# A change to a kernel

A Trainium2 kernel in raw Bass. Each change is traced through the code before it is run; then its result is given, and at the end why.

## The inputs

From the reference program:

~~~python
D_MODEL = 1024
BATCH = 1
SEQ = 256
DEPTH = 2
DEC_BATCH = 8
DEC_SEQ = 8
PAST_LEN = 2048
PAGE_SIZE = 128
N_EVEN = (DEPTH + 1) // 2
N_ODD = DEPTH // 2
RET_HEADS = 4
RET_DK = D_MODEL // 8
RET_DV = D_MODEL // 8
ML_HEADS = 4
ML_DK = D_MODEL // 8
ML_DV = D_MODEL // 8
ML_CONV = 4
HG_HEADS = 8
HG_DK = D_MODEL // 8
HG_DV = D_MODEL // 8
D_FF = 2816
N_EXPERTS = 8
TOP_K = 2
D_FF_EXPERT = 2816
RET_CHUNK = 128
ML_CHUNK = 128
HG_CHUNK = 16
ROPE_BASE = 10000.0
EPS = 1e-6
FORGET_BIAS_LO = 3.0
FORGET_BIAS_HI = 6.0
RET_W = RET_HEADS * RET_DV
ML_W = ML_HEADS * ML_DV
HG_W = HG_HEADS * HG_DV
AB_SPLITS = (RET_HEADS * RET_DK, RET_HEADS * RET_DK, RET_W, RET_W,
             ML_HEADS * ML_DK, ML_HEADS * ML_DK, ML_W, ML_W, ML_HEADS, ML_HEADS)
AB_IN = sum(AB_SPLITS)
C_SPLITS = (HG_HEADS * HG_DK, HG_HEADS * HG_DK, HG_W, HG_W)
C_IN = sum(C_SPLITS)
kernel_name = 'hybrid_retnet_mlstm_hgrn2_moe_step'
~~~

The reference program's inputs, by name, type and shape:

~~~text
x_prompt: float32 [1, 256, 1024]
x_sample: float32 [8, 8, 1024]
state_ret: float32 [1, 8, 4, 128, 128]
state_mlstm_c: float32 [1, 8, 4, 128, 128]
state_mlstm_n: float32 [1, 8, 4, 128]
state_mlstm_m: float32 [1, 8, 4]
state_conv: float32 [1, 8, 3, 1024]
state_hgrn: float32 [1, 8, 8, 128, 128]
ln_mix: float32 [2, 1024]
ln_ffn: float32 [2, 1024]
ln_final: float32 [1024]
w_in_ab: float32 [1, 1024, 4104]
b_gates_ab: float32 [1, 8]
conv_w_ab: float32 [1, 4, 1024]
conv_b_ab: float32 [1, 1024]
ret_gn: float32 [1, 512]
ml_gn: float32 [1, 512]
w_out_ab: float32 [1, 1024, 1024]
w_in_c: float32 [1, 1024, 4096]
hg_lower: float32 [2, 1024]
hg_gn: float32 [1, 1024]
w_out_c: float32 [1, 1024, 1024]
w_ffn_gate: float32 [1, 1024, 2816]
w_ffn_up: float32 [1, 1024, 2816]
w_ffn_down: float32 [1, 2816, 1024]
w_router: float32 [1, 1024, 8]
b_router: float32 [1, 8]
w_moe_gate: float32 [1, 8, 1024, 2816]
w_moe_up: float32 [1, 8, 1024, 2816]
w_moe_down: float32 [1, 8, 2816, 1024]
~~~

## The kernel

This version passes the check below. Parts that the changes do not touch are left out, as marked.

~~~python
import math
from contextlib import ExitStack
import numpy as np
import concourse.bass as bass
from concourse import mybir
F32 = mybir.dt.float32
I32 = mybir.dt.int32
F32R = mybir.dt.float32r
ALU = mybir.AluOpType
ACT = mybir.ActivationFunctionType
AX = mybir.AxisListType
P = 128
D = 1024
KD = D // P
TP = 256
NB, TS = 8, 8
SMP = NB * TS
NT = TP + SMP
BLK = [(0, 128), (128, 128), (256, 64)]
H4 = 4
HG = 8
DH = 128
# ... lines 23 to 38 left out
CHW = [1024, 1024, 768]
NCH = 3
NUNIT = 35
SLOT_OF = [int(s) for s in "01230123012301230123012301230120312"]
# ... lines 43 to 51 left out
AB_STEPS = [(w.rstrip("0123456789"), int("0" + w.lstrip("abcdefghijklmnopqrstuvwxyz_"))) for w in """
    rq x0 x1 x2 x3 x4 x5 x6 x7 carry gates rk rope0 rope1 columns rv score0 score1 mq0 mq1 along weigh0 mq2 along weigh1 conv0 center0 conv1
    silu0 mq3 state0 wh wl wh state1 conv2 wl score2 conv3 silu1 mk0 mk1 silu2 wh silu3 score3 weigh2 mk2
    along weigh3 silu4 wl state2 conv4 mv0 conv5 mk3 state3 conv6 wh silu5 shift4 wh mv1 wl silu6 mv2 mv3
    conv7 center1 silu7 wl mv4 score4 mv5 mo0 weigh4 wh shift5 wl mo1 state4 score5 wh center2 wl mo2
    finish4 weigh5 finish5 center3 center4 conv_out rg0 state5 center5 var0 root0 shift6 score6 mo3 weigh6
    mix0 mix1 wh mix2 gate0 wl rg1 shift7 finish6 score7 mix3 gate1 wh state6 mix4 mix5 wl center6 weigh7
    rg2 finish7 gate2 rg3 center7 gate3 h4 h5 state7 h0 h1 h2 h3
""".split()]
AB_HIGH = [u for name, u in AB_STEPS if name == "h"]
C_GROUP = {"f": 2, "q": 0, "g": 6}
C_STEPS = [(w.rstrip("0123456789"), int("0" + w.lstrip("abcdefghijklmnopqrstuvwxyz_"))) for w in """
    f0 wh wl wh ms f1 forget0 f2 wh f3 ln0 wl forget1 forget2 forget3 q0 q1 wh wl scan0 q2 q3 f4 xa0 da1 f5 xa1
    pa0 wh wl la0 da2 la1 pa1 xa2 wl da3 pa2 xa3 rt f6 la2 f7 wh pa3 da4 da5 xa4 la3 la4 xa5 pa4 forget4 wl da6
    q4 forget5 sig1 pa5 forget6 la5 q5 xa6 la6 wh pa6 forget7 ln1 da7 scan1 xa7 q6 q7 wl la7 pa7 silu1 end0
    xend0 kend0 v0 xb0 v1 pb0 wh db1 wh xb1 wl lb0 turn0 lb1 v2 la8 v3 db2 pb1 v4 wl wh xb2 wl out0 v5 v6 pb2
    lb2 db3 state0 turn1 v7 xb3 lb3 sq0 v8 wh pb3 out1 wl v9 turn2 db4 out2 sq1 db5 xb4 lb4 state1 v10 state2
    pb4 db6 xb5 g0 lb5 turn3 sq2 xb6 wh v11 pb5 out3 wh wl pb6 sq3 lb6 wl g1 db7 xb7 g2 pb7 g3 lb7 end1 state3
    xend1 wh g4 lb8 kend1 wh wl g5 turn4 turn5 silug0 out4 sq4 gate0 out5 sq5 wl gate1 state4 varc0 rootc0
    turn6 gate2 gate3 state5 turn7 g6 out6 sq6 silug1 mixc0 mixc1 mixc2 mixc3 h0 h1 h2 h3 out7 sq7 gate4 gate5
    mixc4 mixc5 h4 h5 varc1 rootc1 g7 state6 silug2 gate6 gate7 mixc6 h6 mixc7 h7 wh wl state7
""".split()]
CONST = {}
# ... lines 75 to 91 left out
def constants():
# ... lines 93 to 105 left out
    half = DH // 2
    inv = (10000.0 ** (-(np.arange(half, dtype=np.float32) / np.float32(half)).astype(np.float64))).astype(np.float32)
# ... lines 108 to 111 left out
    scale = DH ** -0.5
# ... lines 113 to 118 left out
    for h, g in enumerate(GAMMA):
        decay[:, h, :TP] = np.where(t >= s, g ** np.maximum(t - s, 0), 0) * scale
        decay[:SMP, h, TP:] = np.where(same, g ** np.maximum(t8 - s8, 0), 0) * scale
        qdec[:, h, :] = (g ** (np.arange(SMP) % TS + 1.0))[None, :] * scale
# ... lines 123 to 153 left out
def trunk_kernel(nc, A, O):
    with ExitStack() as ctx:
# ... lines 156 to 158 left out
        def S(name):
            if name not in sems:
                sems[name] = ctx.enter_context(nc.semaphore(name))
            return sems[name]
# ... lines 163 to 199 left out
        K = region(2560, KD, NT)
        G = region(5120, KD, NT)
        GC = region(18176, KD, NT)
        V = region(7680, 3, D)
# ... lines 204 to 217 left out
        CUM = region(5120, KD, NT)
        LV = [[region(18176 + (2 * s + i) * 4 * NT, 4, NT) for i in range(2)] for s in range(2)]
# ... lines 220 to 247 left out
        WH = [parts(f"w_hi_{i}", at, UNIT) for i, at in enumerate(SLOT_AT)]
        WL = [parts(f"w_lo_{i}", at + UNIT, UNIT) for i, at in enumerate(SLOT_AT)]
# ... lines 250 to 273 left out
        step = -1
# ... lines 275 to 278 left out
        SRC = small[:, 0:24].rearrange("p (c r h) -> p c r h", c=3, r=2)
# ... lines 280 to 282 left out
        LB = small[:, 128:136]
        OMLB = small[:, 136:144]
# ... lines 285 to 292 left out
        TOTAL = sb("TOTAL", [P, HG])
# ... lines 294 to 326 left out
        RTOK = sb("RTOK", [P, 3])
# ... lines 328 to 372 left out
        def after_empty(eng, name):
            kind, n = ticket[name]
            eng.wait_ge(emptied[kind], n + 1)
        L_FIRST, L_SAMPLE, L_SECOND = slice(0, P), slice(P, P + SMP), slice(P + SMP, NT)
# ... lines 377 to 380 left out
        def level_halves(L, X, j):
            m = 1 << j
            a, b = blocks(X[:, :, 0:P], j), blocks(X[:, :, P:TP], j)
            early, late = blocks(L[:, :, L_FIRST], j), blocks(L[:, :, L_SECOND], j)
# ... lines 385 to 389 left out
            else:
                both, out = blocks(X[:, :, P:NT], j), blocks(L[:, :, 0:P + SMP], j)
                firsts.append((out[:, :, :, 0:m], both[:, :, :, 0:m], both[:, :, :, m - 1:m]))
                s, out = blocks(X[:, :, TP:NT], j), blocks(L[:, :, L_SAMPLE], j)
# ... lines 394 to 397 left out
        def _(pe):
            mm = nc.tensor.matmul
            part = {"act": "act", "dve": "dve", "tile": "act"}
            def open_bank(kind, ahead=0):
                kind = part[kind]
                n = count[kind] + ahead
                b = bank_of(kind, n)
                if b.name in user_of:
                    before, m = user_of[b.name]
                    pe.wait_ge(emptied[before], m + 1)
                return b
            def close_bank(kind, ins, name):
                kind = part[kind]
                assert name not in ticket
                n = count[kind]
                ticket[name] = (kind, n)
                user_of[bank_of(kind, n).name] = (kind, n)
                count[kind] += 1
                ins.then_inc(filled[kind], 1)
# ... lines 417 to 420 left out
            def used_unit(key, kind, name):
                unit_read[place[key]] = (filled[ticket[name][0]], ticket[name][1] + 1)
# ... lines 423 to 426 left out
            def tile_parts(w, cols, src, kind, name, ks, ready=None):
                b = open_bank(kind)
                for k in range(ks):
# ... lines 430 to 433 left out
                    if k == ks - 1:
                        close_bank(kind, ins, name)
# ... lines 436 to 448 left out
            def token_tiles(w, src, key, tag):
                for i, (t0, tn) in enumerate(BLK):
                    b = open_bank("dve")
                    for k in range(KD):
                        ins = product3(b[0:tn, 0:256], [x[:, k, t0:t0 + tn] for x in src], [x[:, k, :] for x in w],
                                       k == 0, k == KD - 1)
                    close_bank("dve", ins, (tag, key[2], i))
# ... lines 456 to 468 stand in the diff
                unit_read[place[key]] = (S("half_used"), h + 1)
            def group_tiles(src, c, first):
                for half in range(2):
                    key = ("ab", c, half)
                    w = need_unit(*key)
                    for j in range(4):
                        b = open_bank("act", j if half == 0 else 0)
                        for q in range(4):
                            k = 4 * half + q
# ... lines 478 to 481 left out
                        if half == 1:
                            close_bank("act", ins, ("ab", c, j))
                        elif first and j == 0:
                            first_tiles(range(KD // 2, KD))
                    if half == 0:
                        ins.then_inc(S("half_used"), 1)
                        half_used(key)
                    else:
                        used_unit(key, "act", ("ab", c, 3))
            def group_tokens(src, c, tag):
                for half in range(2):
                    key = ("ab", c, half)
                    w = need_unit(*key)
                    for i, (t0, tn) in enumerate(BLK):
                        b = open_bank("dve", i if half == 0 else 0)
                        for q in range(4):
                            k = 4 * half + q
                            ins = product3(b[0:tn, :], [x[:, k, t0:t0 + tn] for x in src], [x[:, q, :] for x in w],
                                           k == 0, k == KD - 1)
                        if half == 1:
                            close_bank("dve", ins, (tag, i))
                    if half == 0:
                        ins.then_inc(S("half_used"), 1)
                        half_used(key)
                    else:
                        used_unit(key, "dve", (tag, 2))
            SUMMED = {"n1": 0, "n2": KD - 1, "n3": 2 * (KD - 1)}
            def mean_squares(tag):
                b = open_bank("act")
# ... lines 511 to 515 left out
                else:
                    pe.wait_ge(S("squares_summed"), SUMMED[tag] + KD - 1)
                    total = SQF[tag][:, 0, :]
                    if tag == "n2":
# ... lines 520 to 523 left out
                close_bank("act", ins, (tag, "ms"))
            def token_roots(tag):
                pe.wait_ge(S(tag + "_scale"), 1)
                b = open_bank("act")
                for i, (t0, tn) in enumerate(BLK):
                    ins = mm(b[0:tn, i:i + 1], rsq[0:1, t0:t0 + tn], ones[0:1, 0:1], start=True, stop=True)
                close_bank("act", ins, (tag, "rt"))
            def center(u):
# ... lines 532 to 535 left out
                b = open_bank("act")
                ins = mm(b[:, 0:NT], C("center"), OR[:, u, :], start=True, stop=True)
                close_bank("act", ins, ("cen", u))
            def head_variances(tag, g):
                b = open_bank("act")
# ... lines 541 to 547 left out
                close_bank("act", ins, (tag, "var", g))
            def head_scale(tag, u):
                g = 0 if u in HEADS[0] else 1
                pe.wait_ge(S(tag + "_scales"), g + 1)
                b = open_bank("dve" if g == 0 else "act")
# ... lines 553 to 782 left out
            for m in range(KD):
                b = open_bank("dve")
                for half in range(2):
                    w = need_unit("fd", m, half)
                    for q in range(FT // 2):
                        k = FT // 2 * half + q
# ... lines 789 to 792 left out
                    if half == 0:
                        ins.then_inc(S("fd_half_used"), 1)
                        unit_read[place[("fd", m, 0)]] = (S("fd_half_used"), m + 1)
                close_bank("dve", ins, ("fd", m))
                used_unit(("fd", m, 1), "dve", ("fd", m))
            HC = (HH, HL_C)
            def same_scores(s):
                pe.wait_ge(S("hgrn_k"), 4 * s + 4)
# ... lines 801 to 804 left out
                for h in range(4 * s, 4 * s + 4, 2):
                    b = open_bank("dve")
                    for j in range(2):
                        for i in range(2):
                            at = slice(i * P, (i + 1) * P)
                            ins = mm(b[:, (2 * j + i) * P:(2 * j + i + 1) * P], K[:, h + j, at], Q[:, h + j, at],
                                     start=True, stop=True)
                    close_bank("dve", ins, ("diag", h))
                b = open_bank("dve")
                for h in range(4):
                    ins = mm(b[0:SMP, h * SMP:(h + 1) * SMP], K[:, 4 * s + h, TP:NT], Q[:, 4 * s + h, TP:NT],
                             start=True, stop=True)
                close_bank("dve", ins, ("diag", s, "s"))
            def level_scores(s, j):
                L = LV[s][j % 2]
                pe.wait_ge(S(f"level_mul{s}"), 8 - j)
                if j == 7:
                    b = open_bank("dve")
                    for h in range(4):
                        ins = mm(b[:, h * P:(h + 1) * P], L[:, h, L_FIRST], L[:, h, L_SECOND], start=True, stop=True)
                    close_bank("dve", ins, ("lv", s, j))
                    return
                b = open_bank("dve")
                for h in range(4):
                    ins = mm(b[:, h * P:(h + 1) * P], L[:, h, L_FIRST], L[:, h, L_SECOND],
                             start=True, stop=True)
                close_bank("dve", ins, ("lv", s, j, "p") if j < 3 else ("lv", s, j))
                if j < 3:
                    b = open_bank("dve")
                    for h in range(4):
                        ins = mm(b[0:SMP, h * SMP:(h + 1) * SMP], L[:, h, L_SAMPLE], L[:, h, L_SAMPLE], start=True, stop=True)
                    close_bank("dve", ins, ("lv", s, j))
            part.update(tile="tail_dve")
            for n, (name, u) in enumerate(C_STEPS):
                if name in C_GROUP:
# ... lines 840 to 842 left out
                    def tile_done(key=key, name=("c", name, u)):
                        if name[2] % 2:
                            used_unit(key, "dve", name)
# ... lines 846 to 855 left out
                elif name == "ms":
                    mean_squares("n2")
                elif name == "rt":
                    token_roots("n2")
                elif name == "v":
                    key = ("c", 4 + u // 6, u // 3 % 2)
                    token_block(need_unit(*key), HC, key, ("V", 1, u // 6), u % 3)
                elif name in ("la", "lb"):
                    if u == 0:
                        same_scores("ab".index(name[1]))
                    else:
                        level_scores("ab".index(name[1]), 8 - u)
                elif name == "turn":
                    pe.wait_ge(S("hgrn_kend"), u // 4 + 1)
# ... lines 870 to 875 stand in the diff
                    state_prompt(1, u)
                    piece_along(state_samples(1, u))
            projection_out("oc", (HH_O, HL_O), "hn1")
            pe.wait_ge(S("router_in"), 32)
            b = open_bank("dve")
# ... lines 881 to 887 left out
            close_bank("dve", ins, "logit_rows")
            token_roots("n3")
            pe.wait_ge(S("logits_ready"), 1)
            b = open_bank("dve")
            for i, (t0, tn) in enumerate(BLK):
                ins = nc.tensor.transpose(b[0:tn, i * NE:(i + 1) * NE], LGT[:, t0:t0 + tn], ident[0:NE, 0:NE])
            close_bank("dve", ins, "logits")
            for i, (t0, tn) in enumerate(BLK):
                for g in range(2):
                    b = open_bank("act")
                    for k in range(4):
                        ins = nc.tensor.transpose(b[0:tn, k * P:(k + 1) * P], U_R[:, 4 * g + k, t0:t0 + tn], ident)
                    close_bank("act", ins, ("hn", i, g))
            pe.wait_ge(S("chosen"), 1)
            b = open_bank("dve")
            for i, (t0, tn) in enumerate(BLK):
# ... lines 904 to 906 left out
            for i, (t0, tn) in enumerate(BLK):
                ins = mm(b[:, 3 * NE:4 * NE], ones[0:tn, :], SELM[0:tn, i, :], start=(i == 0), stop=(i == 2))
            close_bank("dve", ins, "ranks")
            after_empty(pe, "ranks")
            after_empty(pe, ("hn", 2, 1))
            def spread():
                for g in range(2):
                    for m in range(4):
                        at = slice((4 * g + m) * P, (4 * g + m + 1) * P)
                        ins = nc.tensor.transpose(banks[g][:, m * CAP:(m + 1) * CAP], XS[:, at], ident)
                    ins.then_inc(S("xg_full"), 1)
            def first_block():
                pe.wait_ge(S("first_slots"), 3)
                for g in range(2):
                    for m in range(4):
                        at = slice((4 * g + m) * P, (4 * g + m + 1) * P)
                        for i, (t0, tn) in enumerate(BLK):
# ... lines 924 to 930 left out
            def residual(i):
                t0, tn = BLK[i]
# ... lines 933 to 936 left out
            def expert_round(it, last):
                def gate_or_up(kind, c, q):
# ... lines 939 to 946 left out
                    wh, wl = [w[SLOT_OF[p]][:, 0:unit_size(p)].rearrange("p (k n) -> p k n", n=CHW[c]) for w in (WH, WL)]
                    for j in range(2):
                        k = 2 * q + j
                        for g, at in bank_columns(c):
                            out = banks[(0 if kind == "g" else 2) + g][:, 0:at.stop - at.start]
                            ins = product3(out, (XGH[:, k, :], XGL[:, k, :]), (wh[:, j, at], wl[:, j, at]),
# ... lines 953 to 960 left out
                def down(c, r):
# ... lines 962 to 967 left out
                    wh, wl = [w[SLOT_OF[p]][:, :].rearrange("p (j n) -> p j n", n=D) for w in (WH, WL)]
# ... lines 969 to 1005 left out
        def _(sp):
# ... lines 1007 to 1011 left out
            def load_dense(n):
                if n >= DSTAGE:
                    sp.wait_ge(S("dense_split"), n - DSTAGE + 1)
                key, c, half = plan[n]
# ... lines 1016 to 1025 left out
                elif key == "ab" and c in WIDE:
                    for k in range(4 * half, 4 * half + 4, 2):
                        src = w_ab[:, k:k + 2, c * 512:(c + 1) * 512]
                        sp.dma_start(v[:, k - 4 * half:k - 4 * half + 2, :], src).then_inc(sem, 16)
# ... lines 1030 to 1102 left out
        def _(act):
            tick = {"n": 0}
            act_step = S("act_step")
            def step(ins):
                tick["n"] += 1
                ins.then_inc(act_step, 1)
                return tick["n"]
            def take(name):
                after_fill(act, name)
                kind, n = ticket[name]
                assert kind in ("act", "tail_act")
                held["kind"] = kind
                return bank_of(kind, n)
            held = {"kind": "act"}
            def free(ins):
                ins.then_inc(emptied[held["kind"]], 1)
# ... lines 1119 to 1126 left out
            def split_dense():
# ... lines 1128 to 1133 left out
                fn(unit_flat(n, DWH), unit_flat(n, DST), ACT.Copy).then_inc(S("dense_hi"), 1)
            def high_of(tag, src, k, hi):
                act.wait_ge(S(tag + "_value"), k + 1)
                fn(hi[:, k, :], src[:, k, :], ACT.Copy).then_inc(S(tag + "_hi"), 1)
# ... lines 1138 to 1157 left out
            fn(RS[:, :], RS[:, :], ACT.Sqrt, scale=1.0 / D, bias=C("eps")).then_inc(S("token_roots"), 1)
            free(fn(prm[:, :], take("prm")[:, 0:NPRM], ACT.Copy))
            def first_high(k):
# ... lines 1161 to 1163 left out
                fn(HH[:, k, :], b[:, 0:NT], ACT.Copy, scale=prow("ln_mix", k)).then_inc(S("n0_hi"), 1)
# ... lines 1165 to 1173 left out
            fn(WGH[:, :, 32:GROW], wgate[:, :, H4:2 * H4], ACT.Copy).then_inc(S("wgate_hi"), 1)
# ... lines 1175 to 1191 left out
            def gate_rows():
# ... lines 1193 to 1198 left out
                fn(Z_R, Z_R, ACT.Identity, bias=gbias[:, 1:2]).then_inc(S("gate_rows"), 1)
# ... lines 1200 to 1202 left out
                fn(L_R, L_R, ACT.Ln, bias=1.0).then_inc(S("gate_rows"), 1)
                act.wait_ge(S("gate_exps_in"), 1)
                fn(wprow[0:H4, :], wprow[0:H4, :], ACT.Exp).then_inc(S("gate_exps"), 1)
                fn(WE_R, WE_R, ACT.Exp).then_inc(S("gate_exps"), 1)
# ... lines 1207 to 1242 left out
            def mixed_high(out, src, u):
                hi = {"mix0": HH, "mix1": HH_O}[out]
                fn(hi[:, u, :], src[:, u, :], ACT.Copy).then_inc(S(out + "_hi"), 1)
# ... lines 1246 to 1249 left out
            def shift(u):
# ... lines 1251 to 1258 left out
                fn(WB[0:SMP, 384:448], WB[0:SMP, 384:448], ACT.Exp,
                   bias=SRC[0:SMP, 2, 0, h:h + 1]).then_inc(S("w_exp"), 1)
            for name, u in AB_STEPS:
                if name in ("rq", "rk"):
                    split_dense()
                    for h in range(4):
                        if h == 3 and name == "rk":
                            split_dense()
                        free(fn((Q, K)[GROUP[name]][:, h, :], take(("ab", GROUP[name], h))[:, 0:NT], ACT.Copy))
# ... lines 1268 to 1279 left out
                elif name == "wh":
                    split_dense()
                elif name == "carry":
                    b = take("carry")
                    act.wait_ge(S("history_zero"), 1)
                    fn(CARRY.rearrange("p k n -> p (k n)"), b[:, 0:192], ACT.Copy)
                    free(fn(NS0, b[:, 192:224], ACT.Copy))
# ... lines 1287 to 1309 left out
                elif name == "h":
# ... lines 1311 to 1313 left out
                    else:
                        after_empty(act, ("hn0", "scale", u))
# ... lines 1316 to 1327 left out
            for u in HEADS[1]:
                after_empty(act, ("hn0", "scale", u))
                mixed_high("mix0", OR, u)
            free(fn(NTO[:, :], take("n_out")[0:36, 0:P], ACT.Copy))
# ... lines 1332 to 1335 left out
            fn(LBT[:, 0:2, :], LBT[:, 0:2, :], ACT.Exp).then_inc(S("lb_exp"), 1)
            projected_out("oab", "n1", U_F, HH_F)
            root("n1")
            for f in range(FT + 1):
                if f > 0:
                    after_empty(act, ("fu", f - 1))
                    fn(FTH[:, f - 1, :], SG[:, (f - 1) % NSG, :], ACT.Copy).then_inc(S("ff_hi"), 1)
# ... lines 1343 to 1346 left out
            for k in range(KD):
                split_dense()
                if k < KD - 1:
                    split_dense()
                squares("n2", lambda k: act.wait_ge(S("fd_added"), k + 1), (k,))
# ... lines 1352 to 1363 stand in the diff
                    fn(chunks, chunks, ACT.Exp).then_inc(S(f"level_exp{s}"), 1)
                else:
                    fn(L[:, :, :], L[:, :, :], ACT.Exp).then_inc(S(f"level_exp{s}"), 1)
            for name, u in C_STEPS:
                if name in ("f", "q") and u < 4:
                    after_empty(act, ("c", name, u))
                    if name == "f":
                        fn(K[:, u, :], K[:, u, :], ACT.Sigmoid).then_inc(S("f_sigmoid"), 1)
                    else:
                        fn(Q[:, u, :], Q[:, u, :], ACT.Silu).then_inc(S("q_silu"), 1)
                elif name == "rt":
# ... lines 1375 to 1385 stand in the diff
                elif name == "silu":
                    after_empty(act, ("c", "q", 7))
                    fn(Q[:, 4:8, :], Q[:, 4:8, :], ACT.Silu).then_inc(S("q_silu"), 1)
                elif name == "silug":
                    at = (slice(0, 4), slice(4, 6), slice(6, 8))[u]
                    after_empty(act, ("c", "g", at.stop - 1))
                    fn(GC[:, at, :], GC[:, at, :], ACT.Silu).then_inc(S("g_silu"), 1)
                elif name in ("xa", "xb"):
# ... lines 1394 to 1401 stand in the diff
                        after_fill(act, ("ss", 1, u - 2, 1))
                    keys(1, u, None)
                elif name == "out":
                    free(fn(OH[:, u, :], take(("num", 1, u))[:, 0:NT], ACT.Copy))
                elif name == "sq":
# ... lines 1407 to 1410 left out
                elif name == "h":
                    after_fill(act, ("hn1", "var", 0 if u in HEADS[0] else 1))
                    after_empty(act, ("hn1", "scale", u))
# ... lines 1414 to 1418 left out
            b = take(("n3", "rt"))
            fn(RTOK[:, 0:2], b[:, 0:2], ACT.Copy)
            free(fn(RTOK[0:SMP, 2:3], b[0:SMP, 2:3], ACT.Copy))
            after_empty(act, ("n3", "rt"))
            for i, (t0, tn) in enumerate(BLK):
                for g in range(2):
                    free(fn(HN[0:tn, i, g * 512:(g + 1) * 512], take(("hn", i, g))[0:tn, :], ACT.Copy,
                            scale=RTOK[0:tn, i:i + 1]))
            act.wait_ge(S("router_diff"), 1)
            fn(GATE[:, :, :], GATE[:, :, :], ACT.Exp).then_inc(S("router_exp"), 1)
            def split_high(done, p, k):
# ... lines 1430 to 1432 left out
                fn(WH[SLOT_OF[p]][:, 0:unit_size(p)], STAGE[:, s, 0:unit_size(p)], ACT.Copy).then_inc(S("unit_hi"), 1)
            def tokens_high(k, g, first):
                act.wait_ge(S("xg_full"), k + g + 1)
                hi = XGH[:, 4 * g:4 * g + 4, :].rearrange("p k n -> p (k n)")
                fn(hi, banks[first + g][:, :], ACT.Copy).then_inc(S("xg_high"), 1)
# ... lines 1438 to 1447 left out
            def expert_round(it, last):
# ... lines 1449 to 1457 left out
                def turned(c):
                    act.wait_ge(S("t_full"), it * NCH + c + 1)
                    for g, at in bank_columns(c):
                        ins = fn(ATH[:, AT_AT[c] + at.start:AT_AT[c] + at.stop], banks[6 + g][:, 0:at.stop - at.start], ACT.Copy)
                    ins.then_inc(S("at_hi"), 1)
                for p in range(NU):
# ... lines 1464 to 1470 left out
                    if p == NU - 1 and last:
# ... lines 1472 to 1474 left out
                        fn(YS[:, 0:512], banks[4][:, :], ACT.Copy).then_inc(S("last_rows"), 1)
                    elif p == NU - 1:
                        act.wait_ge(S("unit_used"), it * NU + CREDIT + NU)
                        act.wait_ge(S("rows_written"), it * 16 + 16 * (NZERO + 1))
                        for g in range(2):
                            ins = fn(YS[:, g * 512:(g + 1) * 512], banks[4 + g][:, :], ACT.Copy)
# ... lines 1481 to 1494 left out
            for i, (t0, tn) in enumerate(BLK):
# ... lines 1496 to 1498 left out
                fn(SS[0:tn, i:i + 1], SS[0:tn, i:i + 1], ACT.Sqrt, scale=1.0 / D, bias=C("eps", tn)).then_inc(
# ... lines 1500 to 1504 left out
        def _(dve):
# ... lines 1506 to 1508 left out
            def step(ins):
                tick["n"] += 1
                ins.then_inc(dve_step, 1)
                dve.wait_ge(dve_step, tick["n"])
            def take(name):
                after_fill(dve, name)
                kind, n = ticket[name]
                assert kind in ("dve", "tail_dve") or "scale" in name
                held["kind"] = kind
                return bank_of(kind, n)
            held = {"kind": "dve"}
            def pad_values():
                v.memset(V[SMP:P, 2, :], 0.0)
# ... lines 1522 to 1525 left out
            def free(ins):
                ins.then_inc(emptied[held["kind"]], 1)
            split = iter(range(NDENSE))
            def split_dense():
# ... lines 1530 to 1533 left out
                v.tensor_tensor(unit_flat(n, DWL), unit_flat(n, DST), unit_flat(n, DWH).bitcast(F32),
                                ALU.subtract).then_inc(S("dense_split"), 1)
            def low(tag, k, src, lo, hi=HH):
                dve.wait_ge(S(tag + "_hi"), k + 1)
                v.tensor_tensor(lo[:, k, :], src[:, k, :], hi[:, k, :].bitcast(F32), ALU.subtract).then_inc(
                    S(tag + "_h"), 1)
            def mixed_low(out, src, u, lo, place):
                dve.wait_ge(S(out + "_hi"), place + 1)
                hi = {"mix0": HH, "mix1": HH_O}[out]
                v.tensor_tensor(lo[:, u, :], src[:, u, :], hi[:, u, :].bitcast(F32), ALU.subtract).then_inc(
# ... lines 1544 to 1588 left out
                    free(v.tensor_copy(V[0:tn, i, 512 * c:512 * (c + 1)], take((("V", 0, c), i))[0:tn, :]))
# ... lines 1590 to 1664 left out
            def mlstm_score(u):
# ... lines 1666 to 1681 left out
                v.tensor_tensor(wps, qe, n0.to_broadcast([P, NB, TS]), ALU.mult).then_inc(S("qn"), 1)
# ... lines 1683 to 1716 left out
            for name, u in AB_STEPS:
# ... lines 1718 to 1736 left out
                elif name == "mv":
                    half, i = u // 3, u % 3
                    tn, at = BLK[i][1], 512 + 256 * half
                    free(v.tensor_copy(V[0:tn, i, at:at + 256], take((("V", 0, 1), half, i))[0:tn, 0:256]))
# ... lines 1741 to 1769 left out
                elif name == "gate":
                    after_empty(dve, ("hn0", "scale", u))
# ... lines 1772 to 1802 left out
            v.tensor_tensor(LBT[:, 0, :], bound[:, 0, :], LBT[:, 2, :], ALU.subtract)
            v.tensor_tensor(LBT[:, 1, :], bound[:, 1, :], LBT[:, 2, :], ALU.subtract).then_inc(S("lb_max"), 1)
# ... lines 1805 to 1807 left out
            step(v.tensor_tensor(LB, LBT[:, 1, :], LBT[:, 2, :], ALU.mult))
            step(v.tensor_scalar(OMLB, LB, -1.0, 1.0, ALU.mult, ALU.add))
            dve.wait_ge(S("stores"), 16 * 6)
            projected_out("oab", "n1", 0, U_F, HL_F, HH_F)
            for f in range(FT + 1):
# ... lines 1813 to 1819 left out
                if f > 0:
                    dve.wait_ge(S("ff_hi"), f)
                    v.tensor_tensor(FTL[:, f - 1, :], SG[:, (f - 1) % NSG, :], FTH[:, f - 1, :].bitcast(F32),
                                    ALU.subtract).then_inc(S("ff_ready"), 1)
# ... lines 1824 to 1828 left out
            for k in range(KD):
# ... lines 1830 to 1835 left out
                gained("n2", 8, k, U_C)
                if k > 0:
                    low("n2", k - 1, U_C, HL_C)
                if k > 1:
                    add_squares("n2", k - 1)
                if k < KD - 1:
                    split_dense()
            low("n2", KD - 1, U_C, HL_C)
# ... lines 1844 to 1862 stand in the diff
                for out, c, ref in firsts:
                    ins = v.tensor_tensor(out, ref.to_broadcast(list(c.shape)), c, ALU.subtract)
# ... lines 1865 to 1870 stand in the diff
                    v.tensor_tensor(L[:, :, L_FIRST], L[:, :, L_FIRST], K[:, at, 0:P], ALU.mult).then_inc(S(f"level_mul{s}"), 1)
                    return
                for out, q, _ in level_halves(L, Q[:, at, :], j)[1]:
                    v.tensor_tensor(out, out, q, ALU.mult)
                for out, k, _ in level_halves(L, K[:, at, :], j)[0]:
# ... lines 1876 to 1879 left out
            def level_scores(s, j):
# ... lines 1881 to 1886 left out
                mask = level[:, j, :].bitcast(mybir.dt.uint32).unsqueeze(1).to_broadcast([P, 4, P])
                b = take(("lv", s, j, "p") if j < 3 else ("lv", s, j))
                free(v.copy_predicated(both, mask, b[:, :].rearrange("p (h n) -> p h n", n=P)))
                if j < 3:
                    b = take(("lv", s, j))
                    mask = slevel[:, j, :].bitcast(mybir.dt.uint32).unsqueeze(1).to_broadcast([SMP, 4, SMP])
                    free(v.copy_predicated(PH[0:SMP, 4 * s:4 * s + 4, 384:448], mask,
                                           b[0:SMP, 0:4 * SMP].rearrange("p (h n) -> p h n", n=SMP)))
                if j == 0:
                    below = C("below").bitcast(mybir.dt.uint32).unsqueeze(1).to_broadcast([P, 4, P])
                    after_empty(dve, ("lv", s, 0, "p"))
                    step(v.copy_predicated(PH[:, 4 * s:4 * s + 4, 0:P], below, both))
                    zero = ZERO[:, 0:P].unsqueeze(1).to_broadcast([P, 4, P])
                    v.copy_predicated(both, below, zero).then_inc(S("chunks_parted"), 1)
            def same_scores(s):
                for h in range(4 * s, 4 * s + 4, 2):
                    b = take(("diag", h))
                    for q in range(2):
                        both = PH[:, h + q, 0:384].rearrange("p (i n) -> p i n", n=P)[:, 0:3:2, :]
                        ins = v.tensor_tensor(both, b[:, 2 * q * P:2 * (q + 1) * P].rearrange("p (i n) -> p i n", n=P),
                                              ident.unsqueeze(1).to_broadcast([P, 2, P]), ALU.mult)
                    free(ins)
                b = take(("diag", s, "s"))
                free(v.tensor_tensor(PH[0:SMP, 4 * s:4 * s + 4, 384:448],
                                     b[0:SMP, 0:4 * SMP].rearrange("p (h n) -> p h n", n=SMP),
                                     ident[0:SMP, 0:SMP].unsqueeze(1).to_broadcast([SMP, 4, SMP]), ALU.mult))
            for name, u in C_STEPS:
                if name in C_GROUP:
                    b = take(("c", name, u))
                    if name == "g" and u < 4:
                        after_fill(dve, ("lv", 0, 0))
                    dst = {"f": K, "q": Q, "g": GC}[name]
# ... lines 1919 to 1942 stand in the diff
                    level_products(s, 7 - u)
                elif name in ("da", "db"):
                    s = "ab".index(name[1])
                    if u > 1:
                        after_fill(dve, ("lv", s, 9 - u))
                    level_differences(s, 7 - u)
                elif name in ("la", "lb"):
                    s = "ab".index(name[1])
                    if u == 0:
                        same_scores(s)
                    else:
                        level_scores(s, 8 - u)
                elif name == "end":
# ... lines 1956 to 1966 stand in the diff
                                    ALU.subtract).then_inc(S("end_diff"), 1)
                elif name == "kend":
                    at = slice(4 * u, 4 * u + 4)
                    dve.wait_ge(S("end_exp"), 2 * u + 2)
                    v.tensor_tensor(K[:, at, :], K[:, at, :], LV[u][1][:, :, :], ALU.mult).then_inc(S("hgrn_kend"), 1)
# ... lines 1972 to 2002 left out
            for i in range(3):
                other = LG[:, i, :].unsqueeze(1).to_broadcast([P, NE, NE])
                me = LG[:, i, :].unsqueeze(2).to_broadcast([P, NE, NE])
# ... lines 2006 to 2009 left out
            step(v.tensor_tensor(CM2[:, :, :], CM2[:, :, :], C("tie").unsqueeze(1).to_broadcast([P, 3, 64]), ALU.mult))
# ... lines 2011 to 2013 left out
            v.tensor_tensor(GATE[:, :, :], LG[:, :, :], V1[:, :].unsqueeze(2).to_broadcast([P, 3, NE]),
                            ALU.subtract).then_inc(S("router_diff"), 1)
# ... lines 2016 to 2021 left out
            for i, (t0, tn) in enumerate(BLK):
# ... lines 2023 to 2037 left out
            step(v.tensor_tensor(ROW_OF[:, 1, :], ROW_OF[:, 1, :], ROW_OF[:, 0, :], ALU.subtract))
# ... lines 2039 to 2044 left out
            def split_low(hi, p):
# ... lines 2046 to 2048 left out
                v.tensor_tensor(WL[w][:, 0:n], STAGE[:, s, 0:n], WH[w][:, 0:n].bitcast(F32), ALU.subtract).then_inc(
                    S("unit_split"), 1)
            def tokens_low(k, g, first):
                dve.wait_ge(S("xg_high"), k + g + 1)
                hi, lo = [X[:, 4 * g:4 * g + 4, :].rearrange("p k n -> p (k n)") for X in (XGH, XGL)]
                v.tensor_tensor(lo, banks[first + g][:, :], hi.bitcast(F32), ALU.subtract).then_inc(S("xg_low"), 1)
# ... lines 2055 to 2134 left out
            for i, (t0, tn) in enumerate(BLK):
                dve.wait_ge(S("x_rows"), i + 1)
                dve.wait_ge(S("half_sum"), i + 4)
                for g in range(2):
                    at = slice(g * 512, (g + 1) * 512)
# ... lines 2140 to 2147 left out
        def _(pool):
# ... lines 2149 to 2168 left out
            def spread(layer, u):
                if u >= 1:
                    after_fill(pool, ("ss", layer, u - 1, 1))
                v1 = V[0:SMP, 2, u * DH:(u + 1) * DH].unsqueeze(1).to_broadcast([SMP, NB // 2, DH])
                m = C("hmask", SMP).unsqueeze(2).to_broadcast([SMP, NB // 2, DH])
# ... lines 2174 to 2195 left out
            for name, u in AB_STEPS:
                if name in ("mq", "mk"):
                    conv_tail(4 * (GROUP[name] - 4) + u)
                elif name == "silu" and u >= 4:
                    pool.wait_ge(S("conv_silu"), u + 1)
                    g.tensor_scalar(K[:, u, :], K[:, u, :], DH ** -0.5, None, ALU.mult).then_inc(S("keys_scaled"), 1)
                elif name == "weigh":
                    if u == 0:
                        pool.wait_ge(S("rope_done"), 2)
                        after_empty(pool, (("V", 0, 0), 2))
                    if u >= H4:
                        after_empty(pool, (("V", 0, 1), (u - H4) // 2, 2))
                    spread(0, u)
                elif name == "state":
                    if 1 <= u <= KD - NST:
                        pool.wait_ge(S(f"state_out_{(u - 1) % NST}"), 16 * stored[(u - 1) % NST])
                        load_state(0, u - 1 + NST)
# ... lines 2213 to 2218 stand in the diff
            for name, u in C_STEPS:
                if name == "turn":
                    if u % 2 == 0:
                        after_empty(pool, (("V", 1, u // 4), u % 4 // 2, 2))
                    spread(1, u)
# ... lines 2224 to 2231 left out
            for i, (t0, tn) in enumerate(BLK):
# ... lines 2233 to 2236 left out
            def fetch(j, dst, name):
                for i, (t0, tn) in enumerate(BLK):
# ... lines 2239 to 2263 left out
    ins = {name[3:]: nc.dram_tensor(name, a.shape, F32, kind="ExternalInput").ap() for name, a in arrays.items()}
# ... lines 2265 to 2268 left out
~~~

## The check

Each version is built for the chip and then run in the instruction-level simulator with its race detector on. The run must end, and the outputs must be finite and agree with the reference within bounds. A version can fail by a data race, a semaphore race, a deadlock, NaN or inf, wrong values, a read of memory that it has not written, or a refusal by the build. The simulator fills memory that was never written with NaN and refuses most reads of bytes that still belong to an earlier tile.

## Change 1, to the kernel above

~~~diff
--- before.py
+++ after.py
@@ -456,13 +456,14 @@
                 used_unit(key, "dve", (tag, key[2], 2))
             def token_block(w, src, key, tag, i):
                 t0, tn = BLK[i]
-                b = open_bank("dve")
+                kind = "act" if tag[1] == 1 else "dve"
+                b = open_bank(kind)
                 for k in range(KD):
                     ins = product3(b[0:tn, 0:256], [x[:, k, t0:t0 + tn] for x in src], [x[:, k, :] for x in w],
                                    k == 0, k == KD - 1)
-                close_bank("dve", ins, (tag, key[2], i))
+                close_bank(kind, ins, (tag, key[2], i))
                 if i == 2:
-                    used_unit(key, "dve", (tag, key[2], 2))
+                    used_unit(key, kind, (tag, key[2], 2))
             def half_used(key):
                 h = len(halves_used)
                 halves_used.append(key)
@@ -870,6 +871,7 @@
                     turn_keys(1, u)
                 elif name == "out":
                     after_empty(pe, (("V", 1, u // 4), u % 4 // 2, 2))
+                    pe.wait_ge(S("vx1"), 1)
                     piece_along(outputs(1, u, PH[:, u, :], lambda: pe.wait_ge(S("chunks_parted"), u // 4 + 1), Q[:, u, TP:NT]))
                 elif name == "state":
                     after_empty(pe, (("V", 1, u // 4), u % 4 // 2, 2))
@@ -1352,12 +1354,22 @@
                 high_of("n2", U_C, k, HH)
             split_dense()
             root("n2")
+            def forget(h):
+                s, i = h // 4, h % 4
+                act.wait_ge(S("f_sigmoid"), h + 1 if s == 0 else 5)
+                fn(LV[s][1][:, i, :], K[:, h, :], ACT.Identity, scale=OMLB[:, h:h + 1], bias=LB[:, h:h + 1]).then_inc(
+                    S("forget"), 1)
+                act.wait_ge(S("forget"), h + 1)
+                fn(K[:, h, :], LV[s][1][:, i, :], ACT.Identity, scale=-1.0, bias=1.0).then_inc(S("hgrn_k"), 1)
             def level_exps(s, j):
                 act.wait_ge(S(f"level_diff{s}"), 8 - j)
                 L = LV[s][j % 2]
                 if j == 7:
                     fn(L[:, :, L_SECOND], CUM[:, 4 * s:4 * s + 4, P:TP], ACT.Exp)
-                    fn(L[:, :, L_FIRST], L[:, :, L_FIRST], ACT.Exp).then_inc(S(f"level_exp{s}"), 1)
+                    for i in range(4):
+                        cum = CUM[:, 4 * s + i, :]
+                        ins = fn(L[:, i, L_FIRST], cum[:, 0:P], ACT.Exp, scale=-1.0, bias=cum[:, 0:1])
+                    ins.then_inc(S(f"level_exp{s}"), 1)
                 elif j >= 3:
                     w = L[:, 0:1, 0:1]
                     chunks = bass.AP(tensor=w.tensor, offset=w.offset, ap=[list(w.ap[0]), [NT, 4], [L_SECOND.start, 2], [1, P]])
@@ -1375,11 +1387,19 @@
                     b = take(("n2", "rt"))
                     fn(RTOK[:, 0:2], b[:, 0:2], ACT.Copy)
                     free(fn(RTOK[0:SMP, 2:3], b[0:SMP, 2:3], ACT.Copy))
+                elif name == "v":
+                    after_empty(act, ("n2", "rt"))
+                    c, half, i = u // 6, u // 3 % 2, u % 3
+                    tn, at = BLK[i][1], 512 * c + 256 * half
+                    b = take((("V", 1, c), half, i))
+                    free(fn(V[0:tn, i, at:at + 256], b[0:tn, 0:256], ACT.Copy, scale=RTOK[0:tn, i:i + 1]))
                 elif name == "wh":
                     split_dense()
                 elif name == "sig":
                     after_empty(act, ("c", "f", 7))
                     fn(K[:, 4:8, :], K[:, 4:8, :], ACT.Sigmoid).then_inc(S("f_sigmoid"), 1)
+                elif name == "forget":
+                    forget(u)
                 elif name == "ln":
                     act.wait_ge(S("hgrn_k"), 4 * u + 4)
                     fn(LV[u][1][:, :, :], LV[u][1][:, :, :], ACT.Ln).then_inc(S("forget_ln"), 1)
@@ -1394,8 +1414,12 @@
                     level_exps("ab".index(name[1]), 7 - u)
                 elif name == "xend":
                     act.wait_ge(S("end_diff"), u + 1)
-                    at = slice(4 * u, 4 * u + 4)
-                    fn(LV[u][1][:, :, :], LV[u][1][:, :, :], ACT.Exp).then_inc(S("end_exp"), 1)
+                    at, end = slice(4 * u, 4 * u + 4), LV[u][1]
+                    for i in range(4):
+                        cum = CUM[:, 4 * u + i, :]
+                        fn(end[:, i, 0:P], cum[:, 0:P], ACT.Exp, scale=-1.0, bias=TOTAL[:, 4 * u + i:4 * u + i + 1])
+                        fn(end[:, i, P:TP], cum[:, P:TP], ACT.Exp, scale=-1.0, bias=cum[:, TP - 1:TP])
+                    fn(end[:, :, TP:NT], end[:, :, TP:NT], ACT.Exp).then_inc(S("end_exp"), 1)
                     fn(ES[:, at, :], CUM[:, at, TP:NT], ACT.Exp).then_inc(S("end_exp"), 1)
                 elif name == "turn":
                     if u >= 2:
@@ -1844,19 +1868,8 @@
             add_squares("n2", KD - 1)
             split_dense()
             scale_of("n2")
-            def forget(h):
-                s, i = h // 4, h % 4
-                dve.wait_ge(S("f_sigmoid"), h + 1 if s == 0 else 5)
-                v.tensor_scalar(LV[s][1][:, i, :], K[:, h, :], OMLB[:, h:h + 1], LB[:, h:h + 1], ALU.mult,
-                                ALU.add).then_inc(S("forget"), 1)
-                dve.wait_ge(S("forget"), h + 1)
-                v.tensor_scalar(K[:, h, :], LV[s][1][:, i, :], -1.0, 1.0, ALU.mult, ALU.add).then_inc(S("hgrn_k"), 1)
             def level_differences(s, j):
                 L, cum = LV[s][j % 2], CUM[:, 4 * s:4 * s + 4, :]
-                if j == 7:
-                    v.tensor_tensor(L[:, :, L_FIRST], cum[:, :, 0:1].to_broadcast([P, 4, P]), cum[:, :, 0:P],
-                                    ALU.subtract).then_inc(S(f"level_diff{s}"), 1)
-                    return
                 firsts, seconds = level_halves(L, cum, j)
                 for out, c, ref in seconds:
                     v.tensor_tensor(out, c, ref.to_broadcast(list(c.shape)), ALU.subtract)
@@ -1865,6 +1878,7 @@
                 ins.then_inc(S(f"level_diff{s}"), 1)
             def level_products(s, j):
                 L, at = LV[s][j % 2], slice(4 * s, 4 * s + 4)
+                dve.wait_ge(S("hgrn_k"), 4 * s + 4)
                 dve.wait_ge(S(f"level_exp{s}"), 8 - j)
                 if j == 7:
                     v.tensor_tensor(L[:, :, L_SECOND], L[:, :, L_SECOND], Q[:, at, P:TP], ALU.mult)
@@ -1919,24 +1933,16 @@
                     free(v.tensor_tensor(dst[:, u, :], b[:, 0:NT], rsq[:, :], ALU.mult))
                 elif name == "wl":
                     split_dense()
-                elif name == "v":
-                    after_empty(dve, ("n2", "rt"))
-                    c, half, i = u // 6, u // 3 % 2, u % 3
-                    tn, at = BLK[i][1], 512 * c + 256 * half
-                    b = take((("V", 1, c), half, i))
-                    free(v.tensor_scalar(V[0:tn, i, at:at + 256], b[0:tn, 0:256], RTOK[0:tn, i:i + 1], None, ALU.mult))
-                elif name == "forget":
-                    forget(u)
                 elif name == "scan":
-                    if u == 0:
-                        pad_values()
                     dve.wait_ge(S("forget_ln"), u + 1)
                     for h in range(4):
                         cum, ln = CUM[:, 4 * u + h, :], LV[u][1][:, h, :]
                         v.tensor_tensor_scan(cum[:, P:NT], C("reset")[:, P:NT], ln[:, P:NT], 0.0, ALU.mult, ALU.add)
                         ins = v.tensor_tensor_scan(backward(cum), C("reset")[:, 0:P], backward(ln), 0.0, ALU.mult, ALU.add)
-                    step(ins)
-                    level_differences(u, 7)
+                    ins.then_inc(S(f"level_diff{u}"), 1)
+                    dve.wait_ge(S(f"level_diff{u}"), 1)
+                    at = slice(4 * u, 4 * u + 4)
+                    v.tensor_tensor(TOTAL[:, at].unsqueeze(2), CUM[:, at, 0:1], CUM[:, at, TP - 1:TP], ALU.add)
                 elif name in ("pa", "pb"):
                     s = "ab".index(name[1])
                     dve.wait_ge(S("q_silu"), 4 + s)
@@ -1956,11 +1962,6 @@
                     at = slice(4 * u, 4 * u + 4)
                     end = LV[u][1]
                     after_fill(dve, ("lv", u, 1))
-                    step(v.tensor_tensor(TOTAL[:, at].unsqueeze(2), CUM[:, at, 0:1], CUM[:, at, TP - 1:TP], ALU.add))
-                    v.tensor_tensor(end[:, :, 0:P], TOTAL[:, at].unsqueeze(2).to_broadcast([P, 4, P]), CUM[:, at, 0:P],
-                                    ALU.subtract)
-                    v.tensor_tensor(end[:, :, P:TP], CUM[:, at, TP - 1:TP].to_broadcast([P, 4, P]), CUM[:, at, P:TP],
-                                    ALU.subtract)
                     cs = CUM[:, at, TP:NT].rearrange("p h (b t) -> p h b t", t=TS)
                     v.tensor_tensor(end[:, :, TP:NT].rearrange("p h (b t) -> p h b t", t=TS),
                                     cs[:, :, :, TS - 1:TS].to_broadcast([P, 4, NB, TS]), cs,
@@ -2213,6 +2214,7 @@
                     store_state(0, u)
                     stored[u % NST] += 1
             after_fill(pool, ("fd", KD - 1))
+            g.memset(V[SMP:P, 2, :], 0.0)
             for u in range(NST):
                 pool.wait_ge(S(f"state_out_{u}"), 16 * stored[u])
                 load_state(1, u)
~~~

### Trace

1. The hunks in order.
 - `token_block`: PSUM part "act" for layer 1, "dve" for layer 0.
 - PE `out`: adds `pe.wait_ge(S("vx1"), 1)`.
 - ACT gains `forget(h)`, which writes LV[s][1] and K and increments `forget` and `hgrn_k`.
 - Level 7 exponents: four ACTIVATEs with scale -1 and bias CUM column 0.
 - ACT step loop: gains `v` and `forget` branches.
 - `xend`: differences folded into `Exp` with a TOTAL or CUM bias.
 - DVE: loses `forget` and the level 7 difference; `level_products` gains a wait on `hgrn_k`.
 - DVE step loop: loses `v`, `forget` and `pad_values`; `scan` now increments `level_diff` and writes TOTAL.
 - DVE `end`: loses TOTAL and two subtractions.
 - Pool: gains `g.memset(V[SMP:P, 2, :], 0.0)` after `("fd", KD - 1)`.

2. `token_block`. Does `tag[1]` select correctly? The C call passes `("V", 1, u // 6)`, so `tag[1]` is 1 and kind is "act". A layer 0 tag `("V", 0, c)` gives "dve". The `ticket` names are unchanged, and `used_unit` takes the semaphore from `ticket[name][0]`. ACT's `take` asserts kind in ("act", "tail_act"), and the "act" part satisfies that. ACT also walks `C_STEPS` in the order in which PE opens banks. Consistent.

3. PE `out` and the Pool memset. The zero rows 64 to 127 of V block 2 used to come from DVE at `scan0`. They now come from Pool, ahead of `spread(1, 0)`. If the spread increments `vx1`, that increment follows the memset on the same cores and the same partitions' queue. The increment's line is left out. For the memset's other side, `after_fill(pool, ("fd", KD - 1))` puts it after every PE product up to the last FFN down projection. Whether another buffer of the n2 stage shares V's columns (7680 to 10752 of the arena) is decided in region lines that are left out. GpSimd writing SBUF from partition 64 is legal.

4. Operands of the ACT `forget`. `fn(LV[s][1][:, i, :], K[:, h, :], ACT.Identity, scale=OMLB[:, h:h + 1], bias=LB[:, h:h + 1])` uses [P, 1] SBUF scale and bias, which an ACTIVATE accepts. LB and OMLB are written by DVE steps before `projected_out("oab", ...)`. The first ACT read follows `after_empty(act, ("c", "f", 0))`, which DVE releases later in its own program than those steps, each of which it waited on. The second ACTIVATE reads LV after `act.wait_ge(S("forget"), h + 1)`. That is a completion wait, so the read after write on one engine is ordered.

5. Where does ACT meet the forget steps? ACT runs its loop `for name, u in C_STEPS:` in list order, and its queue is strict FIFO. The diff does not alter `C_STEPS`. The list starts: f0 wh wl wh ms f1 forget0 f2 wh f3 ln0 wl forget1 forget2 forget3.
 - f0: after DVE empties the bank, `Sigmoid`, so `f_sigmoid` = 1.
 - ms: no visible ACT dependence on later forget steps.
 - f1: `f_sigmoid` = 2.
 - forget0: h = 0, waits for `f_sigmoid` >= 1, which is met. It increments `forget` to 1 and `hgrn_k` to 1.
 - f2, f3: `f_sigmoid` = 3, then 4.
 - ln0: `act.wait_ge(S("hgrn_k"), 4 * u + 4)` with u = 0, so it needs `hgrn_k` >= 4.

6. Can anything outside ACT raise `hgrn_k` from 1 to 4? The DVE `forget`, whose last line was `... ALU.add).then_inc(S("hgrn_k"), 1)`, is deleted, and the DVE `elif name == "forget"` branch goes with it. The only printed increment left is the one inside ACT's `forget`. Its calls for h = 1, 2, 3 stand after ln0 in the list, so ACT is parked at ln0 while the three missing increments sit behind that wait in its own stream. In the former code the same list order was harmless, because DVE reached forget1 to forget3 while ACT waited. No schedule satisfies this wait.

7. Is there a second instance? Later the list reads: pa4 forget4 wl da6 q4 forget5 sig1 pa5 forget6. For h = 4, s = 1 and the wait is `f_sigmoid` >= 5. Steps f0 to f3 give 4; f4 to f7 give nothing because of `u < 4`. The fifth comes from sig1, an ACT step after forget4. So forget4 would block too even if ln0 did not. The second group's ln1 comes after forget7, so ln1 itself would be fine.

8. What stalls behind ln0? `forget_ln` stays 0, so DVE `scan0` never passes `dve.wait_ge(S("forget_ln"), u + 1)`. PE and Pool then run out of released banks or `V` data. The cycle needs only ACT, so the others cannot break it.

9. Scan and level 7. `ins.then_inc(S(f"level_diff{u}"), 1)` replaces the increment of the removed level 7 difference. ACT's j = 7 wait is 8 - 7 = 1, and later levels count on from there, so totals are unchanged. The wait `dve.wait_ge(S(f"level_diff{u}"), 1)` closes the CUM read for TOTAL. CUM[:, :, 0] - CUM[:, :, t] equals scale -1 with bias CUM column 0. `da0` is absent from the list and starts at da1, so no `level_differences(s, 7)` call remains.

10. `xend`. It waits for `end_diff` >= u + 1, which DVE raises after the sample subtraction. The prompt parts now read CUM and TOTAL directly. TOTAL is written on DVE at `scan`, long before `end_diff`. The bias `cum[:, TP - 1:TP]` is [P, 1]. The writes to LV[u][1] follow DVE's `after_fill(dve, ("lv", u, 1))`, whose order passes on through `end_diff`. Sound.

11. ACT `v`. `after_empty(act, ("n2", "rt"))` waits on ACT's own release, so RTOK is complete before it serves as scale. The PSUM read and SBUF write are legal. The added `dve.wait_ge(S("hgrn_k"), 4 * s + 4)` in `level_products` orders K now that ACT writes it.

12. Weighing. The one possible earlier fault is an alias of V under the early memset, and no printed line shows one. The stall at ln0 is certain on every schedule: ACT needs `hgrn_k` at 4 while it holds 1, and the rest is queued behind. The forecast is that the kernel deadlocks, with ACT stopped at ln0 and a second such cycle at forget4.

Verdict before the run: it deadlocks (chance of passing: 2 in 100).

### Result

The version deadlocked.

~~~text
DeadlockException: Deadlock detected!
simulate(): machine quiescent with 28 timeline(s) still parked — deadlock:
  core 0 I-10968: parked on SemWait { wait: SyncWait { sync_type: semaphore, id: 115, ant_name: Some("emptied_by_tail_act"), wait_mode: sem_ge_imm, wait_value: Some(11), wait_reg: None }, receive_overhead_ns: 35 }
  core 0 I-3687: parked on SemWait { wait: SyncWait { sync_type: semaphore, id: 144, ant_name: Some("hgrn_k"), wait_mode: sem_ge_imm, wait_value: Some(4), wait_reg: None }, receive_overhead_ns: 12 }
  core 0 I-6615: parked on SemWait { wait: SyncWait { sync_type: semaphore, id: 121, ant_name: Some("dense_split"), wait_mode: sem_ge_imm, wait_value: Some(64), wait_reg: None }, receive_overhead_ns: 0 }
  core 0 I-7869: parked on SemWait { wait: SyncWait { sync_type: semaphore, id: 144, ant_name: Some("hgrn_k"), wait_mode: sem_ge_imm, wait_value: Some(4), wait_reg: None }, receive_overhead_ns: 8 }
[cut]
~~~

## Trying a fix

Steps 6 and 7 found this. Two parked waits ask `hgrn_k` (id 144) for 4; likely one is ACT's at `ln0`. The printed message is cut. The repair must put `ln0` after `forget3` and `sig1` before `forget4`; reordering `C_STEPS` keeps the work on ACT.

~~~diff
--- before.py
+++ after.py
@@ -62,7 +62,7 @@
 C_GROUP = {"f": 2, "q": 0, "g": 6}
 C_STEPS = [(w.rstrip("0123456789"), int("0" + w.lstrip("abcdefghijklmnopqrstuvwxyz_"))) for w in """
-    f0 wh wl wh ms f1 forget0 f2 wh f3 ln0 wl forget1 forget2 forget3 q0 q1 wh wl scan0 q2 q3 f4 xa0 da1 f5 xa1
-    pa0 wh wl la0 da2 la1 pa1 xa2 wl da3 pa2 xa3 rt f6 la2 f7 wh pa3 da4 da5 xa4 la3 la4 xa5 pa4 forget4 wl da6
-    q4 forget5 sig1 pa5 forget6 la5 q5 xa6 la6 wh pa6 forget7 ln1 da7 scan1 xa7 q6 q7 wl la7 pa7 silu1 end0
+    f0 wh wl wh ms f1 forget0 f2 wh f3 wl forget1 forget2 forget3 ln0 q0 q1 wh wl scan0 q2 q3 f4 xa0 da1 f5 xa1
+    pa0 wh wl la0 da2 la1 pa1 xa2 wl da3 pa2 xa3 rt f6 la2 f7 wh pa3 da4 da5 xa4 la3 la4 xa5 pa4 sig1 forget4 wl da6
+    q4 forget5 pa5 forget6 la5 q5 xa6 la6 wh pa6 forget7 ln1 da7 scan1 xa7 q6 q7 wl la7 pa7 silu1 end0
     xend0 kend0 v0 xb0 v1 pb0 wh db1 wh xb1 wl lb0 turn0 lb1 v2 la8 v3 db2 pb1 v4 wl wh xb2 wl out0 v5 v6 pb2
     lb2 db3 state0 turn1 v7 xb3 lb3 sq0 v8 wh pb3 out1 wl v9 turn2 db4 out2 sq1 db5 xb4 lb4 state1 v10 state2
~~~

ACT now raises `hgrn_k` to 4 before `ln0` asks for it, and `sig1` raises `f_sigmoid` to 5 before `forget4`; `f7` still precedes `sig1`, and `scan0` still follows `ln0`. No semaphore count changes. The remaining risk is an overlap of other data with the early Pool memset of V, or a clash between the V tiles and the pieces of `out`, now in one PSUM part. Passing is somewhat more likely than not. Chance of passing: 62 in 100.

The patched version passed the check.

The run confirms that both reorderings together let the program end with values in bounds; each move was not run alone, and the patched version was not run on a chip. The patch cures the fault and undoes no line of the change. It moves `ln0` behind three more `forget` steps in the list. Its `Ln` had to wait for all four in any case, so no order is added that its wait on `hgrn_k` did not already ask for. It also moves `sig1` ahead of `forget4`, which needs its result. The pass shows neither feared risk, the V overlap or the bank clash, in the simulator.

## Why change 1 failed

The rule comes from the code: ACT walks `C_STEPS` in list order, so an increment that it must make itself cannot stand behind its own wait for it. Before the change the same list worked because DVE ran its own `forget` while ACT waited, and `sig1` on ACT did not stand behind a `forget4` on ACT. A chip would be harmed too (not run): the Trainium skill calls ScalarE's queue strict FIFO, and its page on debugging hangs names unsatisfiable semaphore waits as a cause.

The trace in hindsight. The forecast was right, and steps 5 and 6 decided it. Step 7's second cycle is real in the printed list. No run reached it, and the patched version has removed it.

Step 3 is false in "the same partitions' queue": the memset covers partitions 64 to 127, while `spread` reads V rows 0 to 63. Its order for `vx1` and the aliasing doubt rested on left-out lines. The first result does not settle the order for `vx1`, since that run stopped earlier. The patched version keeps that memset and passed, which closes the doubt for the simulator only.

Step 8's account of where PE and Pool stop was a guess. For PE it is likely false: of the printed waits on `hgrn_k` for 4, DVE's lies behind `scan0`, so the two parked instructions are best read as ACT's and PE's. PE then stops on `hgrn_k` itself and not for want of a bank.

To carry over. When work moves to another engine that follows a shared step list, walk that engine's steps in order. Check that each increment which a wait of that engine needs and which only that engine makes stands before the wait, here `hgrn_k` at `ln0`, where the increments moved, and `f_sigmoid` at `forget4`, where the wait moved.
